# A change to a kernel

A Trainium2 kernel in Tile. Each change is traced through the code before it is run; then its result is given, and at the end why.

## The inputs

From the reference program:

~~~python
D_MODEL = 1024
BATCH = 1
SEQ = 512
DEPTH = 1
DEC_BATCH = 8
DEC_SEQ = 1
PAST_LEN = 2048
PAGE_SIZE = 128
D_MIX = D_MODEL
D_ATT = D_MIX // 2
D_SSM = D_MIX - D_ATT
HEAD_DIM = 64
N_ATT_HEADS = D_ATT // HEAD_DIM
SSM_HEAD_DIM = 64
N_SSM_HEADS = D_SSM // SSM_HEAD_DIM
N_SSM_GROUPS = 2
HEADS_PER_GROUP = N_SSM_HEADS // N_SSM_GROUPS
D_STATE = 128
CONV_W = 4
CONV_DIM = D_SSM + 2 * N_SSM_GROUPS * D_STATE
SSD_CHUNK = 128
Q_BLOCK = 128
D_FF = ((8 * D_MODEL // 3 + 127) // 128) * 128
FFN_RESIDUAL = 0.5
EPS = 1e-6
SPLITS = (D_ATT, 2 * D_ATT, 3 * D_ATT, 3 * D_ATT + N_ATT_HEADS,
          3 * D_ATT + N_ATT_HEADS + D_SSM, 3 * D_ATT + N_ATT_HEADS + D_SSM + CONV_DIM)
N_IN = SPLITS[-1] + N_SSM_HEADS
kernel_name = "hymba_fox_ssd_macaron_step"
F32 = jnp.float32
_first_inputs = setup_inputs
_narrow_inputs = setup_inputs
~~~

The reference program's inputs, by name, type and shape:

~~~text
x_prompt: float32 [1, 512, 1024]
x_sample: float32 [8, 1, 1024]
cache_k: float32 [1, 160, 128, 8, 64]
cache_v: float32 [1, 160, 128, 8, 64]
cache_logf: float32 [1, 160, 128, 8]
page_table: int32 [8, 16]
state_conv: float32 [1, 8, 3, 1024]
state_ssm: float32 [1, 8, 8, 64, 128]
ffn1_norm: float32 [1, 1024]
w_ffn1_in: float32 [1, 1024, 5632]
w_ffn1_out: float32 [1, 2816, 1024]
mix_norm: float32 [1, 1024]
w_in: float32 [1, 1024, 3088]
b_f: float32 [1, 8]
conv_w: float32 [1, 4, 1024]
conv_b: float32 [1, 1024]
dt_bias: float32 [1, 8]
a_log: float32 [1, 8]
d_skip: float32 [1, 8]
att_out_norm: float32 [1, 512]
ssm_out_norm: float32 [1, 512]
w_out: float32 [1, 1024, 1024]
ffn2_norm: float32 [1, 1024]
w_ffn2_in: float32 [1, 1024, 5632]
w_ffn2_out: float32 [1, 2816, 1024]
final_norm: float32 [1024]
~~~

## The kernel

This version passes the check below. Parts that the changes do not touch are left out, as marked.

~~~python
import numpy as np
import concourse.bass as bass
from concourse import mybir
F32 = mybir.dt.float32
F32R = mybir.dt.float32r
BF16 = mybir.dt.bfloat16
I32 = mybir.dt.int32
AF = mybir.ActivationFunctionType
ALU = mybir.AluOpType
AX = mybir.AxisListType
PSUM = bass.MemoryType.PSUM
T = 520
NP = 512
HF = 260
D = 1024
EPS = 1e-6
NEG = -1e30
PARTS = ((0, 8), (8, 16), (16, 22))
MTILES = (
    [("q", i) for i in range(4)] + [("fd", 0), ("k", 0), ("v", 0), ("k", 1), ("v", 1)]
    + [("c", 4), ("c", 5), ("c", 6), ("c", 7), ("k", 2), ("v", 2), ("c", 0), ("c", 1), ("c", 2), ("c", 3)]
    + [("k", 3), ("v", 3)] + [("z", i) for i in range(4)]
)
KRING = 5
KSP = (3,)
V_F1, V_MX, V_F2, V_FN, V_AT, V_SS, V_CW, V_CB, V_DS, V_N = 0, 8, 16, 24, 32, 36, 40, 72, 80, 84
C_ID, C_ON, C_MO, C_LA, C_LS, C_B4, C_MV, C_BO, C_HS, C_N = 0, 128, 256, 384, 512, 640, 644, 652, 656, 658
B_ID, B_MA, B_MS, B_SEL, B_N = 0, 128, 256, 384, 384 + 16 * 128
def shape_constants():
    f = np.zeros((128, C_N), np.float32)
    r = np.zeros((2, 16, 512), np.float32)
    p = np.arange(128)
    f[:, C_ID:C_ID + 128] = np.eye(128)
    f[:, C_ON:C_ON + 128] = 1.0
    hp, bq, gg, half = p // 32, p // 8 % 4, p // 2 % 4, p % 2
    same = (hp[:, None] == hp) & (bq[:, None] == bq) & (half[:, None] == half)
    f[:, C_MO:C_MO + 128] = same & (gg[:, None] < gg[None, :])
    f[127, C_LA:C_LA + 128] = 1.0
    for h in range(8):
# ... lines 40 to 42 left out
    r[1, 8:16, ::128] = 0.0
    f[:, C_B4:C_B4 + 4] = bq[:, None] == np.arange(4)
    f[:, C_MV:C_MV + 8] = (p % 8)[:, None] == np.arange(8)
    f[:, C_BO:C_BO + 4] = (p // 8 % 4)[:, None] == np.arange(4)
    f[:, C_HS:C_HS + 2] = (p // 64)[:, None] == np.arange(2)
    b = np.zeros((128, B_N), np.float32)
    b[:, B_ID:B_ID + 128] = np.eye(128)
    b[:, B_MA:B_MA + 128] = np.where(p[None, :] > p[:, None], NEG, 0.0)
    b[:, B_MS:B_MS + 128] = np.where(p[None, :] < p[:, None], NEG, 0.0)
    for i in range(16):
        for part in range(3):
            b[32 * part + i, B_SEL + i * 128:B_SEL + (i + 1) * 128] = -1.0 if i < 8 else 1.0
    i3 = np.stack([p, p % 32, 2 * hp + half], 1).astype(np.int32)
    return f, b.astype(mybir.dt.np(BF16)), i3, r
def layout(inp):
# ... lines 58 to 65 left out
    w = g["w_in"][0]
    fd = np.concatenate([w[:, 1536:1544], w[:, 3080:3088], np.zeros((D, 112), w.dtype)], 1)
    base = {"q": 0, "k": 512, "v": 1024, "z": 1544, "c": 2056}
    cols = [fd if t == "fd" else w[:, base[t] + 128 * i:base[t] + 128 * (i + 1)] for t, i in MTILES]
    out["wm"] = c(np.stack([a.reshape(8, 128, 128).transpose(1, 0, 2) for a in cols])).reshape(25, 128, 1024)
    out["wp"] = c(g["w_out"][0].reshape(8, 128, 8, 128).transpose(2, 1, 0, 3)).reshape(8, 128, 1024)
# ... lines 72 to 86 left out
    flat = pages.reshape(32, 4)
    lp = np.broadcast_to(pages[:, None, :, :, None, :], (2, 4, 4, 4, 2, 4)).transpose(1, 2, 3, 4, 0, 5).reshape(128, 8)
    out["pt"] = c(np.concatenate([np.broadcast_to(flat.reshape(1, 128), (128, 128)),
                                  np.repeat(flat.T, 32, axis=0), lp], 1).astype(np.int32))
# ... lines 91 to 94 left out
OUTS = {
# ... lines 96 to 98 left out
def unlayout(r):
    c = np.ascontiguousarray
    y = r["y"].reshape(D, T).T
    k, v = (r[n].reshape(512, T).T.reshape(T, 8, 64) for n in "kv")
    lf = r["lf"].T
    cp = r["cp"].transpose(2, 1, 0).reshape(3, 1024)
    cs = r["cs"].transpose(3, 2, 1, 0).reshape(8, 3, 1024)
    sp = r["sp"].T.reshape(8, 64, 128)
    ss = r["ss"].reshape(4, 2, 64, 8, 128).transpose(3, 0, 1, 2, 4).reshape(8, 8, 64, 128)
    return tuple(c(a) for a in (
        y[None, :NP], y[NP:, None], k[None, None, :NP], v[None, None, :NP], lf[None, None, :NP], cp[None, None],
        sp[None, None], k[None, NP:, None], v[None, NP:, None], lf[None, NP:, None], cs[None], ss[None]))
class Program:
    def __init__(self, nc, tc, a, dbg=None):
        self.nc, self.tc, self.a, self.dbg = nc, tc, a, dbg or {}
    def t2(self, name, dt=F32, shape=(128, 528)):
        return self.p2.tile(list(shape), dt, name=name, tag="t2")
    def s8(self, name, dt=F32):
        return self.p8.tile([128, 2048], dt, name=name, tag="s8")
    def w_load(self):
        n = self.w_next_load
        if n >= len(self.units):
            return
        self.w_next_load += 1
        ap, cols = self.units[n]
        raw = self.pw.tile([128, 1024], F32, name=f"wraw{n}", tag="raw", bufs=3)
        self.nc.sync.dma_start(raw[:, :cols], ap)
        self.w_raw[n] = raw
    def w_split(self):
        n = self.w_next_split
        if n >= len(self.units):
            return
        self.w_next_split += 1
        cols = self.units[n][1]
        raw = self.w_raw.pop(n)
        hi = self.pw.tile([128, 1024], F32R, name=f"whi{n}", tag="hi", bufs=2)
        lo = self.pw.tile([128, 1024], F32R, name=f"wlo{n}", tag="lo", bufs=2)
        self.nc.scalar.copy(hi[:, :cols], raw[:, :cols])
        self.nc.vector.tensor_sub(lo[:, :cols], raw[:, :cols], hi[:, :cols])
        self.w_ready[n] = (hi, lo)
        self.w_load()
    def w_take(self):
        n = self.w_next_take
        self.w_next_take += 1
        hi, lo = self.w_ready.pop(n)
        return hi, lo
    def w_start(self):
        a = self.a
        u = []
        for s in "12":
            for lo, hi in PARTS:
                for j in range(lo, hi):
                    u += [(a["wi" + s][2 * j], 1024), (a["wi" + s][2 * j + 1], 1024)]
                for m in range(8):
                    u.append((a["wo" + s][m][:, lo * 128:hi * 128], (hi - lo) * 128))
            if s == "1":
                u += [(a["wm"][m], 1024) for m in range(25)] + [(a["wp"][m], 1024) for m in range(8)]
        self.units = u
        self.w_raw, self.w_ready = {}, {}
        self.w_next_load = self.w_next_split = self.w_next_take = 0
    def mm3(self, out, w, k, x, c0, start, stop):
        hi, lo = w
        ks = slice(k * 128, (k + 1) * 128)
        xh, xl = x
        n = out.shape[-1]
        cs = slice(c0, c0 + n)
        mm = self.nc.tensor.matmul
        mm(out, lhsT=hi[:, ks], rhs=xh[:, cs], start=start, stop=False)
        mm(out, lhsT=hi[:, ks], rhs=xl[:, cs], start=False, stop=False)
        mm(out, lhsT=lo[:, ks], rhs=xh[:, cs], start=False, stop=stop)
    def split_x(self, k, gcol):
        nc = self.nc
        hi = self.t2(f"hh{gcol}_{k}", F32R)
        lo = self.t2(f"hl{gcol}_{k}", F32R)
        g = self.vec[:, gcol + k:gcol + k + 1]
        nc.scalar.activation(hi[:, :T], self.x[k][:, :T], AF.Copy, scale=g)
        nc.vector.scalar_tensor_tensor(lo[:, :T], self.x[k][:, :T], g, hi[:, :T], ALU.mult, ALU.subtract)
        self.h[k] = (hi, lo)
    def square_x(self, k):
        nc = self.nc
        if k == 0:
            self.acc = self.t2("acc")
            nc.scalar.activation(self.acc[:, :T], self.x[0][:, :T], AF.Square)
            return
        sq = self.t2("sq")
        nc.scalar.activation(sq[:, :T], self.x[k][:, :T], AF.Square)
        nc.gpsimd.tensor_add(self.acc[:, :T], self.acc[:, :T], sq[:, :T])
    def rsq(self, acc, n, ps, wide):
        nc = self.nc
        starts = [0, 128, 256, 384] + ([T - 128] if wide else [])
        nb = len(starts)
        m = self.pvs.tile([128, 3, 8], F32, name="rsqt")
        for i, c0 in enumerate(starts):
            nc.tensor.matmul(ps[:, i:i + 1], lhsT=acc[:, c0:c0 + 128], rhs=self.ones[:, 0:1], start=True, stop=True)
        ms, r, t = (m[:, i, :nb] for i in range(3))
        nc.vector.tensor_scalar(ms, ps[:, :nb], 1.0 / n, EPS, ALU.mult, ALU.add)
        self.inv_sqrt(r, t, ms, [128, nb])
        dg = self.t2("dg")
        for i in range(4):
            nc.vector.tensor_scalar_mul(dg[:, i * 128:(i + 1) * 128], self.ident, r[:, i:i + 1])
        nc.tensor.matmul(ps[:, :NP], lhsT=self.ones, rhs=dg[:, :NP], start=True, stop=True)
        if wide:
            nc.vector.tensor_scalar_mul(dg[:, NP:T], self.ident[:, 120:128], r[:, 4:5])
            nc.tensor.matmul(wide, lhsT=self.ones, rhs=dg[:, NP:T], start=True, stop=True)
    def inv_sqrt(self, r, t, ms, shape):
        nc = self.nc
        nc.gpsimd.tensor_tensor(r, ms, self.mhalf.to_broadcast(shape) if len(shape) == 2 else
                                self.mhalf.rearrange("p (a b) -> p a b", a=1).to_broadcast(shape), ALU.pow)
        nc.vector.tensor_mul(t, r, r)
        nc.vector.tensor_mul(t, t, ms)
        nc.vector.tensor_scalar(t, t, -0.5, 1.5, ALU.mult, ALU.add)
        nc.vector.tensor_mul(r, r, t)
    def ffn(self, after):
        nc = self.nc
        pm = self.pmm
        v2 = lambda t: t[:, :T].rearrange("p (a b) -> p a b", b=HF)
        r = None
        for part, (lo, hi) in enumerate(PARTS):
            hid = []
            for j in range(lo, hi):
                pair = []
                for gu in range(2):
                    w = self.w_take()
                    ps = pm.tile([128, 2, 512], F32, name="gu", tag="mm")
                    for k in range(8):
                        for f in range(2):
                            self.mm3(ps[:, f, :HF], w, k, self.h[k], f * HF, k == 0, k == 7)
                    self.w_split()
                    pair.append(ps)
                if r is None:
                    r = self.rsq_ffn()
                gt = self.t2("gt")
                nc.vector.tensor_mul(v2(gt), pair[0][:, :, :HF], v2(r))
                nc.scalar.activation(gt[:, :T], gt[:, :T], AF.Silu)
                s2 = self.t2("s2")
                nc.vector.tensor_mul(v2(s2), pair[1][:, :, :HF], v2(gt))
                hh = self.t2("hidh", F32R)
                hl = self.t2("hidl", F32R)
                nc.scalar.copy(hh[:, :T], s2[:, :T])
                nc.vector.tensor_sub(hl[:, :T], s2[:, :T], hh[:, :T])
                hid.append((hh, hl))
            last = part == len(PARTS) - 1
            for m in range(8):
                w = self.w_take()
                ps = pm.tile([128, 2, 512], F32, name="fo", tag="mm")
                nk = hi - lo
                for k in range(nk):
                    for f in range(2):
                        self.mm3(ps[:, f, :HF], w, k, hid[k], f * HF, k == 0, k == nk - 1)
                self.w_split()
                tmp = self.t2("fot")
                nc.vector.scalar_tensor_tensor(v2(tmp), ps[:, :, :HF], 0.5, v2(r), ALU.mult, ALU.mult)
                (nc.vector if last else nc.gpsimd).tensor_add(self.x[m][:, :T], self.x[m][:, :T], tmp[:, :T])
                if last:
                    after(m)
    def rsq_ffn(self):
        ps = self.pmm.tile([128, 2, 512], F32, name="ss", tag="mm")
        self.rsq(self.acc, D, ps[:, 0], ps[:, 1, 0:T - NP])
        r = self.t2("r")
        self.nc.scalar.copy(r[:, :NP], ps[:, 0])
        self.nc.scalar.copy(r[:, NP:T], ps[:, 1, 0:T - NP])
        return r
    def setup_cache(self):
        nc, a, pc = self.nc, self.a, self.pc
        pt = pc.tile([128, 168], I32, name="pt")
        ci = pc.tile([128, 3], I32, name="ci")
        nc.scalar.dma_start(pt, a["pt"])
        nc.scalar.dma_start(ci, a["ci"])
        ix = pc.tile([128, 168], I32, name="ix")
        for c0, c1, mul, col in ((0, 128, 128, 0), (128, 160, 32, 1), (160, 168, 8, 2)):
            nc.vector.tensor_scalar(ix[:, c0:c1], pt[:, c0:c1], mul, None, ALU.mult)
            nc.vector.tensor_tensor(ix[:, c0:c1], ix[:, c0:c1], ci[:, col:col + 1].to_broadcast([128, c1 - c0]), ALU.add)
        self.ix, self.ptr = ix, pt
        v16 = pc.tile([16, 3], F32, name="v16")
        nc.scalar.dma_start(v16, a["v16"])
        self.v16 = v16
        self.scv = pc.tile([128, 8, 4, 8], F32, name="scv")
        nc.scalar.dma_start(self.scv[:, :, 0:3, :], a["sc"].rearrange("p (c j b) -> p c j b", j=3, b=8))
        self.cwh = pc.tile([128, 40], F32, name="cwh")
        nc.vector.tensor_scalar_mul(self.cwh, self.vec[:, V_CW:V_CW + 40], 0.5)
        self.kv_t = {}
        self.kv_next = 0
        self.sm = {}
        ones_t = self.t2("onesr")
        nc.vector.memset(ones_t[:, :511], 1.0)
        for s in range(2):
            lf = self.t2(f"lf{s}")
            for j in range(4):
                nc.gpsimd.indirect_dma_start(
                    out=lf[:, j * 128:(j + 1) * 128], out_offset=None, in_=a["lc"],
                    in_offset=bass.IndirectOffsetOnAxis(ap=ix[:, 160 + 4 * s + j:161 + 4 * s + j], axis=0))
            ex = self.t2(f"ex{s}")
            nc.vector.memset(ex[:, 0:1], 0.0)
            nc.vector.tensor_tensor_scan(ex[:, 1:512], ones_t[:, :511], lf[:, 0:511], 0.0, ALU.mult, ALU.add)
            tot = pc.tile([128, 1], F32, name=f"tot{s}")
            nc.vector.tensor_add(tot, ex[:, 511:512], lf[:, 511:512])
            self.sm[s] = {"ex": ex, "tot": tot}
    def kv_load(self):
        n = self.kv_next
        if n >= 64:
            return
        self.kv_next += 1
        nc, a = self.nc, self.a
        t = self.s8(f"kv{n}")
        if n < 32:
            for j in range(4):
                if j in KSP:
                    pg = nc.sync.value_load(self.ptr[0:1, 4 * n + j:4 * n + j + 1], min_val=0, max_val=159)
                    nc.sync.dma_start(t[:, j * 512:(j + 1) * 512], a["kc"].rearrange("(a p) w -> a p w", p=128)[bass.ds(pg, 1)].rearrange("o p w -> p (o w)"))
                else:
                    nc.gpsimd.indirect_dma_start(
                        out=t[:, j * 512:(j + 1) * 512], out_offset=None, in_=a["kc"],
                        in_offset=bass.IndirectOffsetOnAxis(ap=self.ix[:, 4 * n + j:4 * n + j + 1], axis=0))
        else:
            nc.gpsimd.indirect_dma_start(
                out=t[:, :], out_offset=None, in_=a["vc"],
                in_offset=bass.IndirectOffsetOnAxis(ap=self.ix[:, 96 + n:97 + n], axis=0))
        self.kv_t[n] = t
    def small(self, name, shape):
        return self.psm.tile(list(shape), F32, name=name, tag=name)
    def bank(self, name, tag="a"):
        return self.pbg.tile([128, 512], F32, name=name, tag=tag, bufs={"a": 4, "att": 1, "smp": 1}[tag])
    def main_half(self, i, f):
# ... lines 322 to 325 left out
        ps = self.pmain.tile([128, 512], F32, name="mps", tag="m")
        for k in range(8):
            self.mm3(ps[:, :HF], self.mw, k, self.h[k], f * HF, k == 0, k == 7)
        if f == 1:
            self.w_split()
        if self.r is None:
            p0, p1 = self.bank("rs0"), self.bank("rs1")
            self.rsq(self.acc, D, p0, p1[:, 0:T - NP])
# ... lines 334 to 348 left out
        elif kind in "kv":
            d = self.k if kind == "k" else self.v
            if f == 0:
                d[t] = self.t2(f"{kind}{t}")
            nc.vector.tensor_mul(d[t][:, cs], ps[:, :HF], self.r[:, cs])
            if f == 1:
                nc.scalar.copy((self.ks if kind == "k" else self.vs)[:, t, :], d[t][:, NP:T])
                nc.sync.dma_start(a[kind][t], d[t][:, :T])
        elif kind == "fd":
            if f == 0:
                self.fd = self.t2("fd")
# ... lines 360 to 378 left out
    def fd_chain(self):
        nc, a = self.nc, self.a
        R = lambda t, n=T: t[:16, :n]
        w, e, z, z2, p = (self.t2("fd" + n) for n in ("w", "e", "z", "s", "p"))
        fd = self.fd
# ... lines 384 to 387 left out
        nc.scalar.activation(R(e), R(e), AF.Exp, scale=-1.0)
# ... lines 389 to 417 left out
    def selb(self, i):
        return self.cb[0:80, B_SEL + i * 128:B_SEL + (i + 1) * 128]
# ... lines 420 to 446 left out
    def vnat(self, hp):
        nc = self.nc
        ps = self.bank("vnp")
        for kt in range(4):
            nc.tensor.transpose(ps[:, kt * 128:(kt + 1) * 128], self.v[hp][:, kt * 128:(kt + 1) * 128], self.ident)
        t = self.t2(f"vn{hp}")
        nc.scalar.copy(t[:, :NP], ps)
        self.vn[hp] = t
# ... lines 455 to 464 left out
        ps = []
# ... lines 466 to 474 left out
    def att2(self, hp, qb):
        nc = self.nc
        out = []
        n = 128 * (qb + 1)
        for h, p in enumerate(self.ap.pop((hp, qb))):
            ps = self.bank(f"pt{h}")
            for kt in range(qb + 1):
                nc.tensor.transpose(ps[:, kt * 128:(kt + 1) * 128], p[:, kt * 128:(kt + 1) * 128], self.ident)
            t = self.t2(f"pT{h}")
            nc.scalar.copy(t[:, :n], ps[:, :n])
            out.append(t)
        self.apt[hp, qb] = out
# ... lines 487 to 492 left out
        for kt in range(qb + 1):
# ... lines 494 to 508 left out
        for hp in range(4):
# ... lines 510 to 522 left out
        ps = self.bank("offp")
# ... lines 524 to 533 left out
    def snew_step(self):
        nc = self.nc
        pr = self.small("pr", [128, 32])
        nc.vector.tensor_mul(pr, self.qs.rearrange("p a b -> p (a b)"), self.ks.rearrange("p a b -> p (a b)"))
        ps = self.bank("snp")
        self.sn = self.small("sn", [1, 2, 4, 4, 2])
        for h in range(2):
            nc.tensor.matmul(ps[0:1, h * 32:(h + 1) * 32], lhsT=self.cf[:, C_HS + h:C_HS + h + 1], rhs=pr, start=True, stop=True)
        for h in range(2):
            for s in range(2):
                src = ps[0:1, h * 32:(h + 1) * 32].rearrange("o (a c b) -> o a c b", a=4, c=2)
                nc.scalar.copy(self.sn[:, s, :, :, h], src[:, :, s, :])
# ... lines 546 to 549 left out
        ps = self.bank("rowp")
# ... lines 551 to 564 left out
    def sc2(self, s):
        nc, m = self.nc, self.sm[s]
        ps = self.bank("fp")
        nc.tensor.matmul(ps[:, 0:1], lhsT=m["f"], rhs=self.ones[0:1, 0:1], start=True, stop=True)
        f = self.small("fcol", [128, 1])
        nc.scalar.copy(f, ps[:, 0:1])
        nc.vector.tensor_scalar_mul(m["ex"][:, :NP], m["ex"][:, :NP], f)
    def fin(self, s):
        nc, m = self.nc, self.sm[s]
        sn = self.sn[:, s].rearrange("o a b h -> o (a b) h")
        u = self.small("fin", [1, 4, 16, 2])
        mt, al, en, L = (u[:, i] for i in range(4))
        nc.vector.tensor_max(mt, m["mm"], sn)
        nc.vector.tensor_sub(al, m["mm"], mt)
        nc.vector.tensor_sub(en, sn, mt)
        nc.scalar.activation(u[:, 1:3], u[:, 1:3], AF.Exp)
        nc.vector.tensor_mul(L, al, m["l32"])
        nc.vector.tensor_add(L, L, en)
        nc.vector.reciprocal(L, L)
        nc.vector.tensor_mul(al, al, L)
        nc.vector.tensor_mul(en, en, L)
        ps = self.bank("fnp")
        nc.tensor.matmul(ps[:, 0:64], lhsT=self.ones[0:1, :], rhs=u[:, 1:3].rearrange("o i q h -> o (i q h)"), start=True, stop=True)
        m["fb"] = self.small(f"fb{s}", [128, 2, 4, 4, 2])
        nc.scalar.copy(m["fb"].rearrange("p i a b h -> p (i a b h)"), ps[:, 0:64])
    def sc3(self, s):
        nc, m = self.nc, self.sm[s]
        if s == 0:
            self.pz = self.s8("pz")
            nc.gpsimd.memset(self.pz, 0.0)
        ps = self.bank("pzp")
        for e in range(4):
            nc.tensor.transpose(ps[:, e * 128:(e + 1) * 128], m["ex"][:, e:NP:4], self.ident)
        for e in range(4):
            for h in range(2):
                src = ps[:, e * 128:(e + 1) * 128].rearrange("p (a b g h) -> p h a b g", a=4, b=4, g=4)[:, h]
                dst = self.pz[:, :]
                dst = bass.AP(dst.tensor, dst.offset + e * 512 + h, [dst.ap[0], (2, 4), (40, 4), (128, 4)])
                (nc.scalar.copy if h else nc.vector.tensor_copy)(dst, src)
    def v_step(self, n):
# ... lines 605 to 615 left out
        if n % 16 == 15:
# ... lines 617 to 620 left out
            self.sm[s]["om"] = om
    def o_step(self, s):
        nc, m = self.nc, self.sm[s]
        ps = self.bank("osp")
        for hp in range(4):
            nc.tensor.matmul(ps[:, hp * 4:hp * 4 + 4], lhsT=m["om"][:, hp * 128:(hp + 1) * 128], rhs=self.cf[:, C_BO:C_BO + 4], start=True, stop=True)
        t = self.small("ot", [128, 4, 4])
        for h in range(2):
            rows = slice(64 * h, 64 * h + 64)
            o = self.atts[rows, 0:4, 4 * s:4 * s + 4]
            nc.vector.tensor_tensor(t[rows], ps[rows, 0:16].rearrange("p (a b) -> p a b", b=4), m["fb"][rows, 0, :, :, h], ALU.mult)
            nc.vector.tensor_tensor(o, m["fb"][rows, 1, :, :, h], self.vs[rows, :, 4 * s:4 * s + 4], ALU.mult)
        o = self.atts[:, 0:4, 4 * s:4 * s + 4]
        nc.vector.tensor_add(o, o, t)
    def fdT(self):
        nc = self.nc
        ps = self.bank("fdp")
# ... lines 638 to 644 left out
        ps2 = self.bank("aep")
        nc.tensor.matmul(ps2[:, 0:64], lhsT=self.cf[:, C_LA:C_LA + 128], rhs=self.nat[:, 1].rearrange("p c h -> p (c h)"), start=True, stop=True)
        for hp in range(4):
            lt = hc[:16, hp * 128:(hp + 1) * 128]
            nc.tensor.matmul(ps2[:, 64 + hp * 8:72 + hp * 8], lhsT=lt, rhs=self.lfdt[:16, NP:T], start=True, stop=True)
            nc.tensor.matmul(ps2[:, 96 + hp * 8:104 + hp * 8], lhsT=lt, rhs=self.sci[:16, NP:T], start=True, stop=True)
        ae = ps2[:, 0:64].rearrange("p (c h) -> p c h", h=16)[:, :, 8:16]
        self.dend = self.small("dend", [128, 4, 8])
        self.dece = self.small("dece", [128, 4, 8])
        self.nega = self.small("nega", [128, 4, 8])
        nc.vector.tensor_tensor(self.dend, ae, self.nat[:, 1, :, 8:16], ALU.subtract)
        nc.scalar.activation(self.dend, self.dend, AF.Exp)
        nc.scalar.activation(self.dece, ae, AF.Exp)
        nc.vector.tensor_scalar_mul(self.nega, self.nat[:, 1, :, 8:16], -1.0)
        self.dtb, self.dab = self.small("dtb", [128, 4, 8]), self.small("dab", [128, 4, 8])
        nc.scalar.copy(self.dtb.rearrange("p a b -> p (a b)"), ps2[:, 64:96])
        nc.scalar.activation(self.dab.rearrange("p a b -> p (a b)"), ps2[:, 96:128], AF.Exp)
    def xT(self, c):
        nc = self.nc
        ps = self.bank("xtp")
        for i in range(4):
            nc.tensor.transpose(ps[:, i * 128:(i + 1) * 128], self.xc[i][:, c * 128:(c + 1) * 128], self.ident)
        t = self.t2(f"xdt{c}")
        v = lambda z: z.rearrange("p (h d) -> p h d", d=64)
        bc = lambda z: z.rearrange("p (h o) -> p h o", o=1).to_broadcast([128, 8, 64])
        nc.vector.tensor_tensor(v(t[:, :NP]), v(ps), bc(self.nat[:, 0, c, 8:16]), ALU.mult)
        self.xdt[c] = t
    def bT(self, g):
        nc = self.nc
        ps = self.bank("btp")
        for c in range(4):
            nc.tensor.transpose(ps[:, c * 128:(c + 1) * 128], self.xc[4 + g][:, c * 128:(c + 1) * 128], self.ident)
        t = self.t2(f"bn{g}")
        nc.scalar.copy(t[:, :NP], ps)
        self.bn[g] = t
    def st(self, c):
        nc = self.nc
        v = lambda z: z.rearrange("p (h d) -> p h d", d=64)
        bc = lambda z: z.rearrange("p (h o) -> p h o", o=1).to_broadcast([128, 8, 64])
        xd = self.t2("xdd")
        nc.vector.tensor_tensor(v(xd[:, :NP]), v(self.xdt[c][:, :NP]), bc(self.dend[:, c]), ALU.mult)
        ps = self.bank("stp")
        for g in range(2):
            nc.tensor.matmul(ps[:, g * 256:(g + 1) * 256], lhsT=self.bn[g][:, c * 128:(c + 1) * 128], rhs=xd[:, g * 256:(g + 1) * 256], start=True, stop=True)
        h = self.t2(f"hst{c}")
        if c == 0:
            nc.scalar.copy(h[:, :NP], ps)
        else:
            nc.vector.tensor_tensor(v(h[:, :NP]), v(self.hs[c - 1][:, :NP]), bc(self.dece[:, c]), ALU.mult)
            nc.vector.tensor_add(h[:, :NP], ps, h[:, :NP])
        self.hs[c] = h
        if c == 3:
            nc.sync.dma_start(self.a["sp"], h[:, :NP])
    def gT(self, g):
        nc = self.nc
        ps = self.bank("gp")
        for c in range(4):
            cs = slice(c * 128, (c + 1) * 128)
            nc.tensor.matmul(ps[:, cs], lhsT=self.xc[4 + g][:, cs], rhs=self.xc[6 + g][:, cs], start=True, stop=True)
        t = self.t2(f"g{g}")
        nc.scalar.copy(t[:, :NP], ps)
        self.gm[g] = t
    def eh(self, h):
        nc = self.nc
        g = h // 4
        x, y = self.bank("ax"), self.bank("ay")
        nc.tensor.matmul(x, lhsT=self.selb(8 + h), rhs=self.parts, start=True, stop=True)
        nc.tensor.matmul(y, lhsT=self.selb(8 + h), rhs=self.parts, start=True, stop=False)
        ms = self.cb[:, B_MS:B_MS + 128].rearrange("p (o t) -> p o t", o=1).to_broadcast([128, 4, 128])
        nc.tensor.matmul(y, lhsT=self.cb[:, B_ID:B_ID + 128], rhs=ms, start=False, stop=True)
        e1, e = self.t2(f"e1_{h}"), self.t2(f"e_{h}")
        nc.scalar.activation(e1[:, :NP], x, AF.Exp)
        for c in range(4):
            cs = slice(c * 128, (c + 1) * 128)
            nc.scalar.activation(e[:, cs], y[:, cs], AF.Exp, bias=self.nega[:, c, h:h + 1])
        nc.vector.tensor_mul(e1[:, :NP], e1[:, :NP], self.xc[6 + g][:, :NP])
        nc.vector.tensor_mul(e[:, :NP], e[:, :NP], self.gm[g][:, :NP])
        self.e1[h], self.e[h] = e1, e
    def yh(self, hp):
        nc = self.nc
        yb = self.bank("yps")
        for c in range(4):
            cs = slice(c * 128, (c + 1) * 128)
            for j in range(2):
                h = 2 * hp + j
                o = yb[64 * j:64 * j + 64, cs]
                nc.tensor.matmul(o, lhsT=self.xdt[c][:, h * 64:(h + 1) * 64], rhs=self.e[h][:, cs], start=True, stop=(c == 0))
            if c:
                for j in range(2):
                    h = 2 * hp + j
                    o = yb[64 * j:64 * j + 64, cs]
                    nc.tensor.matmul(o, lhsT=self.hs[c - 1][:, h * 64:(h + 1) * 64], rhs=self.e1[h][:, cs], start=False, stop=True)
        x = self.xc[hp]
        nc.vector.scalar_tensor_tensor(x[:, :NP], x[:, :NP], self.vec[:, V_DS + hp:V_DS + hp + 1], yb, ALU.mult, ALU.add)
    def gate(self, hp):
        x = self.xc[hp]
        self.nc.vector.scalar_tensor_tensor(x[:, :NP], x[:, :NP], 0.5, self.sz[hp][:, :NP], ALU.mult, ALU.mult)
        self.square_out(hp // 2, x)
    def ssm_bc(self):
        nc = self.nc
        ps = self.bank("bcp")
        nc.tensor.transpose(ps[:32, :128], self.sc8[:, 4:8, :].rearrange("p c b -> p (c b)"), self.ident)
        t = self.t2("bct")
        nc.scalar.copy(t[:32, :128], ps[:32, :128])
        self.bct = t
        nc.vector.tensor_mul(self.xds, self.sc8[:, 0:4, :], self.dtb)
    def ssm_bcast(self, g, bh):
        nc = self.nc
        out = []
        for i in range(2):
            r0 = i * 16 + g * 8 + bh * 4
            f, b = self.t2("flat"), self.t2(f"bc{i}")
            nc.sync.dma_start(f[0:1, :NP].rearrange("o (b n) -> o b n", n=128), self.bct[r0:r0 + 4, :128])
            nc.gpsimd.partition_broadcast(b[:, :NP], f[0:1, :NP])
            out.append(b)
        self.bcs = out
    def ssm_u(self, hp, bh):
        nc, a = self.nc, self.a
        H, W = self.t2("sH"), self.t2("sW")
        bcb, bcc = (t[:, :NP] for t in self.bcs)
        ds = slice(bh * 512, (bh + 1) * 512)
        bs = slice(4 * bh, 4 * bh + 4)
        nc.sync.dma_start(H[:, :NP], a["s0"][hp][:, ds])
        v = lambda t: t.rearrange("p (b n) -> p b n", n=128)
        cc = lambda t: t[:, hp, bs].rearrange("p (b o) -> p b o", o=1).to_broadcast([128, 4, 128])
        H, W = H[:, :NP], W[:, :NP]
        nc.gpsimd.tensor_tensor(v(H), v(H), cc(self.dab), ALU.mult)
        nc.vector.tensor_tensor(v(W), v(bcb), cc(self.xds), ALU.mult)
        nc.gpsimd.tensor_add(H, H, W)
        nc.sync.dma_start(a["ss"][hp][:, ds], H)
        nc.vector.tensor_mul(W, H, bcc)
        nc.vector.tensor_reduce(self.ys[:, hp, bs], v(W), AX.X, ALU.add)
    def ssm_out(self):
        nc = self.nc
        t = self.small("yst", [128, 4, 8])
        ds = self.vec[:, V_DS:V_DS + 4].rearrange("p (a o) -> p a o", o=1).to_broadcast([128, 4, 8])
        nc.vector.tensor_tensor(t, self.sc8[:, 0:4, :], ds, ALU.mult)
        nc.vector.tensor_add(t, t, self.ys)
        for hp in range(4):
            nc.vector.scalar_tensor_tensor(self.atts[:, 4 + hp, :], t[:, hp, :], 0.5, self.sz[hp][:, NP:T], ALU.mult, ALU.mult)
    def square_out(self, key, t):
        nc = self.nc
        sq = self.t2("osq")
        nc.scalar.activation(sq[:, :NP], t[:, :NP], AF.Square)
        if key in self.oacc:
            nc.vector.tensor_add(self.oacc[key][:, :NP], self.oacc[key][:, :NP], sq[:, :NP])
        else:
            self.oacc[key] = sq
    def out_norm(self, key, tiles, gcol, n, i0):
        nc = self.nc
        ps = self.bank("ons")
        self.rsq(self.oacc[key], n, ps, None)
        for i, t in enumerate(tiles):
            nc.vector.scalar_tensor_tensor(t[:, :NP], t[:, :NP], self.vec[:, gcol + i:gcol + i + 1], ps, ALU.mult, ALU.mult)
            hi, lo = self.t2(f"mh{i0 + i}", F32R), self.t2(f"ml{i0 + i}", F32R)
            nc.scalar.copy(hi[:, :NP], t[:, :NP])
            nc.vector.tensor_sub(lo[:, :NP], t[:, :NP], hi[:, :NP])
            self.mixed[i0 + i] = (hi, lo)
    def out_norm_sample(self):
        nc = self.nc
        sx = self.t2("sx")
        sq, r = (sx[:, i * 64:(i + 1) * 64].rearrange("p (c b) -> p c b", b=8) for i in range(2))
        nc.vector.tensor_mul(sq, self.atts, self.atts)
        ps = self.bank("sns")
        nc.tensor.matmul(ps[:, :64], lhsT=self.ones, rhs=sq.rearrange("p c b -> p (c b)"), start=True, stop=True)
        ms, t = self.small("sms", [128, 3, 8]), self.small("smt", [128, 3, 8])
        for g, (c0, c1, n) in enumerate(((0, 4, 512), (4, 6, 256), (6, 8, 256))):
            nc.vector.tensor_reduce(ms[:, g, :], ps[:, c0 * 8:c1 * 8].rearrange("p (c b) -> p b c", b=8), AX.X, ALU.add)
            nc.vector.tensor_scalar(ms[:, g, :], ms[:, g, :], 1.0 / n, EPS, ALU.mult, ALU.add)
        self.inv_sqrt(r[:, 0:3, :], t, ms, [128, 3, 8])
        g = self.vec[:, V_AT:V_AT + 8].rearrange("p (c o) -> p c o", o=1).to_broadcast([128, 8, 8])
        nc.vector.tensor_tensor(sq, self.atts, g, ALU.mult)
        for g, (c0, c1) in enumerate(((0, 4), (4, 6), (6, 8))):
            rb = r[:, g:g + 1, :].to_broadcast([128, c1 - c0, 8])
            nc.vector.tensor_tensor(sq[:, c0:c1, :], sq[:, c0:c1, :], rb, ALU.mult)
        for i in range(8):
            hi, lo = self.mixed[i]
            nc.scalar.copy(hi[:, NP:T], sq[:, i, :])
            nc.vector.tensor_sub(lo[:, NP:T], sq[:, i, :], hi[:, NP:T])
    def mixer(self):
        nc, tc = self.nc, self.tc
        self.r = None
        self.q, self.k, self.v, self.vn, self.xc, self.sz = {}, {}, {}, {}, {}, {}
        self.ap, self.apt, self.att, self.xdt, self.bn, self.hs, self.gm, self.e, self.e1 = ({} for _ in range(9))
        self.mixed, self.oacc = {}, {}
        with (
            tc.tile_pool(name="pmain", bufs=2, space=PSUM, reuse_waits="tile") as self.pmain,
            tc.tile_pool(name="pbg", bufs=1, space=PSUM, reuse_waits="tile") as self.pbg,
        ):
            self.qz = self.s8("qz")
            nc.gpsimd.memset(self.qz, 0.0)
            sm = self.small
            self.qs, self.ks, self.vs, self.xds, self.ys = (sm(n, [128, 4, 8]) for n in ("qs", "ks", "vs", "xds", "ys"))
            self.atts = sm("atts", [128, 8, 8])
            self.sc8, self.cpo = sm("sc8", [128, 8, 8]), sm("cpo", [128, 8, 3])
            spill = self.pd.tile([8, 128, T], F32, name="spill")
            for k in range(8):
                nc.sync.dma_start(spill[k], self.x[k][:, :T])
            self.x = None
            self.schedule()
            self.x = [self.t2(f"xr{k}") for k in range(8)]
            for k in range(8):
                nc.sync.dma_start(self.x[k][:, :T], spill[k])
        h, self.h = self.mixed, [None] * 8
        with tc.tile_pool(name="pout", bufs=4, space=PSUM, reuse_waits="tile") as pm:
            v2 = lambda t: t[:, :T].rearrange("p (a b) -> p a b", b=HF)
            for m in range(8):
                w = self.w_take()
                ps = pm.tile([128, 2, 512], F32, name="op", tag="mm")
# ... lines 854 to 860 left out
    def schedule(self):
        S, end = {}, {}
        def add(name, cost, fn, deps, lat=3.0, prio=0):
            S[name] = (cost, fn, deps, lat, prio)
        kt = lambda kind, i: f"m{MTILES.index((kind, i))}.1"
        add("fdT", 2.0, self.fdT, [kt("fd", 0)], lat=6.0, prio=2)
        add("off", 1.0, self.off_step, [kt("fd", 0)], prio=3)
        add("snew", 0.5, self.snew_step, [kt("k", 3)], prio=3)
        for n in range(32):
            add(f"K{n}", 0.95, lambda n=n: self.k_step(n), [kt("q", 3)] + ([f"K{n-1}"] if n else []), lat=0.0, prio=1)
            add(f"V{n}", 0.95, lambda n=n: self.v_step(n), ["K31", f"sc3{n // 16}"] + ([f"V{n-1}"] if n else []), lat=0.0, prio=1)
        for s in range(2):
            add(f"sc1{s}", 0.5, lambda s=s: self.sc1(s), [f"K{16 * s + 15}", "off"], lat=5.0, prio=1)
            add(f"sc2{s}", 0.5, lambda s=s: self.sc2(s), [f"sc1{s}"], prio=1)
            add(f"sc3{s}", 1.0, lambda s=s: self.sc3(s), [f"sc2{s}", "K31"] + (["V15"] if s else []), lat=5.0, prio=1)
            add(f"fin{s}", 0.2, lambda s=s: self.fin(s), [f"sc1{s}", "snew"], lat=1.0, prio=1)
            add(f"o{s}", 0.9, lambda s=s: self.o_step(s), [f"V{16 * s + 15}", f"fin{s}"], prio=1)
        u = [(hp, qb) for hp in range(4) for qb in range(4)]
        for i, (hp, qb) in enumerate(u):
            d = [kt("q", hp), kt("k", hp), kt("fd", 0)] + ([f"T{u[i-1][0]}.{u[i-1][1]}"] if i else [])
            add(f"S{hp}.{qb}", 0.45 * (qb + 1) + 0.5, lambda hp=hp, qb=qb: self.att1(hp, qb), d, lat=4.0, prio=2)
            d = [f"S{hp}.{qb}"] + ([f"P{u[i-1][0]}.{u[i-1][1]}"] if i else [])
            add(f"T{hp}.{qb}", 0.14 * (qb + 1), lambda hp=hp, qb=qb: self.att2(hp, qb), d, lat=2.0, prio=2)
            add(f"P{hp}.{qb}", 0.22 * (qb + 1), lambda hp=hp, qb=qb: self.att3(hp, qb), [f"T{hp}.{qb}", f"vn{hp}"], prio=2)
        for hp in range(4):
            add(f"vn{hp}", 0.3, lambda hp=hp: self.vnat(hp), [kt("v", hp)], prio=3)
        for c in range(4):
            add(f"xT{c}", 0.3, lambda c=c: self.xT(c), [kt("c", 3), "fdT"], prio=2)
            add(f"st{c}", 0.9, lambda c=c: self.st(c), [f"xT{c}", "bT0", "bT1"] + ([f"st{c-1}"] if c else []), prio=2)
        for g in range(2):
            add(f"bT{g}", 0.3, lambda g=g: self.bT(g), [kt("c", 4 + g)], prio=2)
            add(f"gT{g}", 0.9, lambda g=g: self.gT(g), [kt("c", 6 + g)], prio=2)
        add("bc", 0.2, self.ssm_bc, [kt("c", 3), "fdT"], prio=2)
        prev = "bc"
        for g in range(2):
            for bh in range(2):
                add(f"sb{g}{bh}", 0.0, lambda g=g, bh=bh: self.ssm_bcast(g, bh), [prev], lat=4.0, prio=2)
                prev = f"sb{g}{bh}"
                for i in range(2):
                    add(f"su{2 * g + i}{bh}", 0.0, lambda hp=2 * g + i, bh=bh: self.ssm_u(hp, bh), [prev], lat=4.0, prio=2)
                    prev = f"su{2 * g + i}{bh}"
        add("so", 0.0, self.ssm_out, [prev] + [kt("z", i) for i in range(4)], prio=2)
        for h in range(8):
            add(f"E{h}", 0.7, lambda h=h: self.eh(h), [f"gT{h // 4}", "fdT"] + ([f"Y{(h - 2) // 2}"] if h >= 2 else []), lat=4.0, prio=2)
        for hp in range(4):
            add(f"Y{hp}", 1.8, lambda hp=hp: self.yh(hp), [f"E{2 * hp}", f"E{2 * hp + 1}", "st3"], prio=2)
            add(f"g{hp}", 0.0, lambda hp=hp: self.gate(hp), [f"Y{hp}", kt("z", hp)], prio=2)
        add("na", 1.0, lambda: self.out_norm("a", [self.att[i] for i in range(4)], V_AT, 512, 0), ["P3.3"])
        for g in range(2):
            add(f"ns{g}", 1.0, lambda g=g: self.out_norm(g, [self.xc[2 * g], self.xc[2 * g + 1]], V_SS + 2 * g, 256, 4 + 2 * g),
                [f"g{2 * g}", f"g{2 * g + 1}"])
        add("nx", 0.3, self.out_norm_sample, ["o0", "o1", "so", "na", "ns0", "ns1"])
        for i in range(25):
            for f in range(2):
                prev = [f"m{i}.0"] if f else ([f"m{i-1}.1"] if i else [])
                add(f"m{i}.{f}", 2.7, lambda i=i, f=f: self.main_half(i, f), prev, lat=4.0, prio=-1)
        t, log = 0.0, []
        arrive = {n: 0.0 for n in range(KRING)}
        last = [0.0]
        todo = set(S)
        cand = {}
        while todo:
            best = None
            for n in todo:
                cost, fn, deps, lat, prio = S[n]
                if any(d in todo for d in deps):
                    continue
                ready = max([end[d] + S[d][3] for d in deps] + [0.0])
                if n[0] in "KV" and n[1:].isdigit():
                    ready = max(ready, arrive[int(n[1:]) + (32 if n[0] == "V" else 0)])
                if prio < 0:
                    ready = 0.0
                key = (max(ready, t), -prio, ready, n)
                if best is None or key < best[0]:
                    best = (key, n)
            (start, _, _, _), n = best
# ... lines 937 to 940 left out
            end[n] = t
            log.append((round(start, 1), n))
            todo.remove(n)
            if n[0] in "KV" and n[1:].isdigit():
                j = int(n[1:]) + (32 if n[0] == "V" else 0) + KRING
                last[0] = max(last[0] + 3.1, t + 4.0)
                arrive[j] = last[0]
        if self.dbg.get("log"):
            print(log)
    def run(self):
        nc, tc, a = self.nc, self.tc, self.a
        with (
            tc.tile_pool(name="const", bufs=1) as pc,
            tc.tile_pool(name="p2", bufs=56) as self.p2,
            tc.tile_pool(name="p8", bufs=6) as self.p8,
            tc.tile_pool(name="pw", bufs=2) as self.pw,
            tc.tile_pool(name="psm", bufs=1) as self.psm,
            tc.tile_pool(name="pvs", bufs=2) as self.pvs,
            tc.tile_pool(name="pd", bufs=1, space=bass.MemoryType.DRAM) as self.pd,
        ):
            self.w_start()
            self.pc = pc
            self.vec = pc.tile([128, V_N], F32, name="vec")
            self.cf = pc.tile([128, C_N], F32, name="cf")
            self.cb = pc.tile([128, B_N], BF16, name="cb")
            self.mhalf = pc.tile([128, 1], F32, name="mhalf")
            nc.vector.memset(self.mhalf, -0.5)
            self.ones = self.cf[:, C_ON:C_ON + 128]
            self.ident = self.cf[:, C_ID:C_ID + 128]
            self.x = [self.t2(f"x{k}") for k in range(8)]
            self.h = [None] * 8
            nc.scalar.dma_start(self.vec, a["vec"])
            for k in range(8):
                nc.scalar.dma_start(self.x[k][:, :T], a["xT"][k])
                if k in (0, 2, 4):
                    self.w_load()
            nc.scalar.dma_start(self.cf, a["cf"])
            nc.scalar.dma_start(self.cb, a["cb"])
            for k in range(8):
                self.split_x(k, V_F1)
                if k == 0:
                    self.w_split()
                if k == 3:
                    self.w_split()
                self.square_x(k)
            self.setup_cache()
            for _ in range(KRING):
                self.kv_load()
            def to_mix(m):
                self.split_x(m, V_MX)
                self.square_x(m)
            def to_end(m):
                self.square_x(m)
            with tc.tile_pool(name="pmm", bufs=4, space=PSUM, reuse_waits="tile") as self.pmm:
                self.ffn(to_mix)
                if "x1" in a:
                    for k in range(8):
                        nc.sync.dma_start(a["x1"][k], self.x[k][:, :T])
                    return
            self.mixer()
            if "x2" in a:
                for k in range(8):
                    nc.sync.dma_start(a["x2"][k], self.x[k][:, :T])
                return
            with tc.tile_pool(name="pmm2", bufs=4, space=PSUM, reuse_waits="tile") as self.pmm:
                self.ffn(to_end)
                r = self.rsq_ffn()
                for k in range(8):
                    o = self.t2("yo")
                    nc.vector.scalar_tensor_tensor(o[:, :T], self.x[k][:, :T], self.vec[:, V_FN + k:V_FN + k + 1], r[:, :T], ALU.mult, ALU.mult)
                    nc.sync.dma_start(a["y"][k], o[:, :T])
def kernel(**inputs):
# ... lines 1013 to 1018 left out
    for n, v in arrays.items():
        a[n[3:]] = nc.dram_tensor(n, v.shape, mybir.dt.from_np(v.dtype), kind="ExternalInput").ap()
    for n, s in OUTS.items():
        a[n] = nc.dram_tensor("out_" + n, s, F32, kind="ExternalOutput").ap()
# ... lines 1023 to 1027 left out
~~~

## The check

Each version is built for the chip and then run in the instruction-level simulator with its race detector on. The run must end, and the outputs must be finite and agree with the reference within bounds. A version can fail by a data race, a semaphore race, a deadlock, NaN or inf, wrong values, a read of memory that it has not written, or a refusal by the build. The simulator fills memory that was never written with NaN and refuses most reads of bytes that still belong to an earlier tile. Tile gives a tile its slot at its first write; tiles of one tag take their slots in the order in which the code first writes them, while other ready work may be reordered; a deadlock over slots is found when the kernel is built.

## Change 1, to the kernel above

~~~diff
--- before.py
+++ after.py
@@ -17,9 +17,9 @@
 NEG = -1e30
 PARTS = ((0, 8), (8, 16), (16, 22))
 MTILES = (
-    [("q", i) for i in range(4)] + [("fd", 0), ("k", 0), ("v", 0), ("k", 1), ("v", 1)]
-    + [("c", 4), ("c", 5), ("c", 6), ("c", 7), ("k", 2), ("v", 2), ("c", 0), ("c", 1), ("c", 2), ("c", 3)]
-    + [("k", 3), ("v", 3)] + [("z", i) for i in range(4)]
+    [("q", i) for i in range(4)] + [("fd", 0), ("k", 0), ("v", 0)]
+    + [("c", 4), ("c", 5), ("c", 6), ("c", 7), ("k", 1), ("v", 1), ("c", 0), ("c", 1), ("c", 2), ("c", 3)]
+    + [("k", 2), ("v", 2), ("k", 3), ("v", 3)] + [("z", i) for i in range(4)]
 )
 KRING = 5
 KSP = (3,)
@@ -202,13 +202,12 @@
             nc.tensor.matmul(wide, lhsT=self.ones, rhs=dg[:, NP:T], start=True, stop=True)
     def inv_sqrt(self, r, t, ms, shape):
         nc = self.nc
-        nc.gpsimd.tensor_tensor(r, ms, self.mhalf.to_broadcast(shape) if len(shape) == 2 else
-                                self.mhalf.rearrange("p (a b) -> p a b", a=1).to_broadcast(shape), ALU.pow)
+        nc.gpsimd.tensor_tensor(r, ms, self.mhalf[:shape[0]].to_broadcast(shape), ALU.pow)
         nc.vector.tensor_mul(t, r, r)
         nc.vector.tensor_mul(t, t, ms)
         nc.vector.tensor_scalar(t, t, -0.5, 1.5, ALU.mult, ALU.add)
         nc.vector.tensor_mul(r, r, t)
-    def ffn(self, after):
+    def ffn(self, after, early=None):
         nc = self.nc
         pm = self.pmm
         v2 = lambda t: t[:, :T].rearrange("p (a b) -> p a b", b=HF)
@@ -237,6 +236,8 @@
                 nc.scalar.copy(hh[:, :T], s2[:, :T])
                 nc.vector.tensor_sub(hl[:, :T], s2[:, :T], hh[:, :T])
                 hid.append((hh, hl))
+                if early is not None and j == 3:
+                    early()
             last = part == len(PARTS) - 1
             for m in range(8):
                 w = self.w_take()
@@ -757,20 +758,22 @@
             nc.sync.dma_start(f[0:1, :NP].rearrange("o (b n) -> o b n", n=128), self.bct[r0:r0 + 4, :128])
             nc.gpsimd.partition_broadcast(b[:, :NP], f[0:1, :NP])
             out.append(b)
-        self.bcs = out
-    def ssm_u(self, hp, bh):
+        self.bcs[g, bh] = out
+    def ssm_u(self, hp, g, bh):
         nc, a = self.nc, self.a
         H, W = self.t2("sH"), self.t2("sW")
-        bcb, bcc = (t[:, :NP] for t in self.bcs)
+        bcb, bcc = (t[:, :NP] for t in self.bcs[g, bh])
         ds = slice(bh * 512, (bh + 1) * 512)
         bs = slice(4 * bh, 4 * bh + 4)
         nc.sync.dma_start(H[:, :NP], a["s0"][hp][:, ds])
         v = lambda t: t.rearrange("p (b n) -> p b n", n=128)
         cc = lambda t: t[:, hp, bs].rearrange("p (b o) -> p b o", o=1).to_broadcast([128, 4, 128])
         H, W = H[:, :NP], W[:, :NP]
-        nc.gpsimd.tensor_tensor(v(H), v(H), cc(self.dab), ALU.mult)
+        for b in range(4):
+            hb = H[:, b * 128:(b + 1) * 128]
+            nc.scalar.activation(hb, hb, AF.Copy, scale=self.dab[:, hp, 4 * bh + b:4 * bh + b + 1])
         nc.vector.tensor_tensor(v(W), v(bcb), cc(self.xds), ALU.mult)
-        nc.gpsimd.tensor_add(H, H, W)
+        nc.vector.tensor_add(H, H, W)
         nc.sync.dma_start(a["ss"][hp][:, ds], H)
         nc.vector.tensor_mul(W, H, bcc)
         nc.vector.tensor_reduce(self.ys[:, hp, bs], v(W), AX.X, ALU.add)
@@ -803,19 +806,24 @@
     def out_norm_sample(self):
         nc = self.nc
         sx = self.t2("sx")
-        sq, r = (sx[:, i * 64:(i + 1) * 64].rearrange("p (c b) -> p c b", b=8) for i in range(2))
+        sq = sx[:, 0:64].rearrange("p (c b) -> p c b", b=8)
+        m = self.pvs.tile([8, 3, 3], F32, name="nxt")
+        dg = self.pvs.tile([8, 3, 8], F32, name="nxd")
+        ms, r, t = (m[:, i, :] for i in range(3))
         nc.vector.tensor_mul(sq, self.atts, self.atts)
         ps = self.bank("sns")
-        nc.tensor.matmul(ps[:, :64], lhsT=self.ones, rhs=sq.rearrange("p c b -> p (c b)"), start=True, stop=True)
-        ms, t = self.small("sms", [128, 3, 8]), self.small("smt", [128, 3, 8])
         for g, (c0, c1, n) in enumerate(((0, 4, 512), (4, 6, 256), (6, 8, 256))):
-            nc.vector.tensor_reduce(ms[:, g, :], ps[:, c0 * 8:c1 * 8].rearrange("p (c b) -> p b c", b=8), AX.X, ALU.add)
-            nc.vector.tensor_scalar(ms[:, g, :], ms[:, g, :], 1.0 / n, EPS, ALU.mult, ALU.add)
-        self.inv_sqrt(r[:, 0:3, :], t, ms, [128, 3, 8])
+            for c in range(c0, c1):
+                nc.tensor.matmul(ps[:8, g:g + 1], lhsT=sq[:, c, :], rhs=self.ones[:, 0:1], start=(c == c0), stop=(c == c1 - 1))
+            nc.vector.tensor_scalar(ms[:, g:g + 1], ps[:8, g:g + 1], 1.0 / n, EPS, ALU.mult, ALU.add)
+        self.inv_sqrt(r, t, ms, [8, 3])
+        for g in range(3):
+            nc.vector.tensor_scalar_mul(dg[:, g, :], self.ident[:8, :8], r[:, g:g + 1])
+        nc.tensor.matmul(ps[:, 8:32], lhsT=self.ones[:8, :], rhs=dg.rearrange("p g b -> p (g b)"), start=True, stop=True)
         g = self.vec[:, V_AT:V_AT + 8].rearrange("p (c o) -> p c o", o=1).to_broadcast([128, 8, 8])
         nc.vector.tensor_tensor(sq, self.atts, g, ALU.mult)
         for g, (c0, c1) in enumerate(((0, 4), (4, 6), (6, 8))):
-            rb = r[:, g:g + 1, :].to_broadcast([128, c1 - c0, 8])
+            rb = ps[:, 8 + 8 * g:16 + 8 * g].rearrange("p (o b) -> p o b", o=1).to_broadcast([128, c1 - c0, 8])
             nc.vector.tensor_tensor(sq[:, c0:c1, :], sq[:, c0:c1, :], rb, ALU.mult)
         for i in range(8):
             hi, lo = self.mixed[i]
@@ -826,7 +834,7 @@
         self.r = None
         self.q, self.k, self.v, self.vn, self.xc, self.sz = {}, {}, {}, {}, {}, {}
         self.ap, self.apt, self.att, self.xdt, self.bn, self.hs, self.gm, self.e, self.e1 = ({} for _ in range(9))
-        self.mixed, self.oacc = {}, {}
+        self.mixed, self.oacc, self.bcs = {}, {}, {}
         with (
             tc.tile_pool(name="pmain", bufs=2, space=PSUM, reuse_waits="tile") as self.pmain,
             tc.tile_pool(name="pbg", bufs=1, space=PSUM, reuse_waits="tile") as self.pbg,
@@ -891,15 +899,14 @@
             add(f"bT{g}", 0.3, lambda g=g: self.bT(g), [kt("c", 4 + g)], prio=2)
             add(f"gT{g}", 0.9, lambda g=g: self.gT(g), [kt("c", 6 + g)], prio=2)
         add("bc", 0.2, self.ssm_bc, [kt("c", 3), "fdT"], prio=2)
-        prev = "bc"
+        prev = ["bc"]
         for g in range(2):
             for bh in range(2):
-                add(f"sb{g}{bh}", 0.0, lambda g=g, bh=bh: self.ssm_bcast(g, bh), [prev], lat=4.0, prio=2)
-                prev = f"sb{g}{bh}"
+                add(f"sb{g}{bh}", 0.0, lambda g=g, bh=bh: self.ssm_bcast(g, bh), [prev[-3] if len(prev) > 3 else "bc"], lat=4.0, prio=2)
                 for i in range(2):
-                    add(f"su{2 * g + i}{bh}", 0.0, lambda hp=2 * g + i, bh=bh: self.ssm_u(hp, bh), [prev], lat=4.0, prio=2)
-                    prev = f"su{2 * g + i}{bh}"
-        add("so", 0.0, self.ssm_out, [prev] + [kt("z", i) for i in range(4)], prio=2)
+                    add(f"su{2 * g + i}{bh}", 0.0, lambda hp=2 * g + i, g=g, bh=bh: self.ssm_u(hp, g, bh), [f"sb{g}{bh}", prev[-2] if len(prev) > 2 else "bc"], lat=5.0, prio=2)
+                    prev.append(f"su{2 * g + i}{bh}")
+        add("so", 0.0, self.ssm_out, prev[1:] + [kt("z", i) for i in range(4)], prio=2)
         for h in range(8):
             add(f"E{h}", 0.7, lambda h=h: self.eh(h), [f"gT{h // 4}", "fdT"] + ([f"Y{(h - 2) // 2}"] if h >= 2 else []), lat=4.0, prio=2)
         for hp in range(4):
@@ -983,16 +990,17 @@
                 if k == 3:
                     self.w_split()
                 self.square_x(k)
-            self.setup_cache()
-            for _ in range(KRING):
-                self.kv_load()
+            def early():
+                self.setup_cache()
+                for _ in range(KRING):
+                    self.kv_load()
             def to_mix(m):
                 self.split_x(m, V_MX)
                 self.square_x(m)
             def to_end(m):
                 self.square_x(m)
             with tc.tile_pool(name="pmm", bufs=4, space=PSUM, reuse_waits="tile") as self.pmm:
-                self.ffn(to_mix)
+                self.ffn(to_mix, early)
                 if "x1" in a:
                     for k in range(8):
                         nc.sync.dma_start(a["x1"][k], self.x[k][:, :T])
~~~

### Trace

1. The hunks, in the diff's order.
   - `MTILES`: the same 25 names; (k,1), (v,1), (k,2), (v,2) move behind `c` tiles. It feeds `wm` in `layout`, the main loop and `kt`.
   - `inv_sqrt`: the exponent operand becomes `self.mhalf[:shape[0]].to_broadcast(shape)`.
   - `ffn`: new argument `early`, called at `j == 3`.
   - `ssm_bcast`, `ssm_u`: pairs kept in `self.bcs[g, bh]`; the decay multiply moves from GpSimd to four ScalarE activations, the add to VectorE. Tag t2.
   - `out_norm_sample`: sums moved to TensorE; tiles `nxt` [8,3,3] and `nxd` [8,3,8] in `pvs`; PSUM columns 0:3 and 8:32 of `sns`; `sms`, `smt` go.
   - `mixer`: `self.bcs = {}`.
   - `schedule`: new dependencies of `sb`, `su`, `so`.
   - `run`: `setup_cache` and five `kv_load` move into `early`.

2. `MTILES` counts 4 + 3 + 4 + 2 + 4 + 2 + 2 + 4 = 25, as `range(25)` and `reshape(25, 128, 1024)` need. New indices: q 0-3, fd 4, k0 5, v0 6, c4-c7 7-10, k1 11, v1 12, c0-c3 13-16, k2 17, v2 18, k3 19, v3 20, z 21-24. Weights and lookups both come from the list, so no matrix is mispaired.

3. Does a consumer rely on an order that moved? `snew` names only k3 and reads all of `ks` and `qs`; k0 to k2 stand at 5, 11, 17, before 19, and the `m` chain is serial. `bc` names c3 (16) and reads `sc8[:, 4:8]`, from c4-c7 (7-10), which are earlier. The `S` units name q, k and fd, and `vn` names its v. `xT` names c3, with c0-c2 before it.

4. `o_step` reads `self.vs` for all four hp but has no dependency on v3. Can it be emitted before m20.1? `o0` needs `fin0`, which needs `snew`, which needs m19.1. If m19.1 ends at time t, `snew` is ready at t+4, `fin` no sooner than t+7.5, `o` no sooner than t+8.7. m20.0 and m20.1 take 2.7 each and are always ready. The key is `max(ready, t)`, so they fill t to t+5.4 unless other ready work keeps PE taken. Attention units alternate latencies of 4 and 2, leaving gaps. Separately, V15 needs load 47: after K0 near 25, loads come 3.1 apart, so V15 cannot come before about 155. k3 and v3 keep indices 19 and 20, so this margin is about what it was. Not proven from the list alone, since the clock-advance lines of `schedule` are omitted, but no line moves toward failure.

5. `inv_sqrt`: for `rsq`, `mhalf[:128]` is [128,1] broadcast to [128,nb], as before. For the new caller it is [8,1] to [8,3], matching `r` and `ms`, which are `m[:, i, :]` of [8,3,3]. All are SBUF, so GpSimd touches no PSUM.

6. `early`: the PARTS are 0-8, 8-16, 16-22, so `j == 3` occurs once, in part 0. The second call `self.ffn(to_end)` leaves it None, so nothing is set up twice. First readers of `ix`, `cwh`, `scv`, `sm`, `kv_t` all sit in the mixer, after the first `ffn`. `self.vec`, read by `cwh`, is loaded before. `kv_next = 0` is set before the five `kv_load` calls. `value_load` reads `ptr` after its DMA is written, and the DMA is in the same call.

7. t2 slots around `early`: x 8, h 16, r 1, hid 8, then `onesr`, `lf0`, `ex0`, `lf1`, `ex1`, with gt, s2 and dying acc/dg: about 43. At the end of part 0: 8 + 16 + 1 + 16 + 2 (ex) plus a few temporaries, below 56. In the last part hid holds 12 and the old h pairs have been read for the last time before the m loop writes 16 new ones: 8 + 12 + 16 + 1 + 2 + few = about 43. s8 takes five of six, then `qz` is the sixth, as before.

8. `sb`/`su` by hand. `prev = ["bc"]`: sb00 waits bc; su00 waits sb00, bc; su10 waits sb00, bc. `prev` has length 3, so sb01 waits bc. su01 waits sb01 and `prev[-2]` = su00; su11 waits su10. Length 5: sb10 waits `prev[-3]` = su10; su20 waits sb10, su01. Last: su31 waits sb11 and su30. Every `su` waits on its own `sb`, so `self.bcs[g, bh]` exists. `so` waits `prev[1:]`, all eight. `self.bcs` is reset in `mixer` before `schedule`.

9. Does keeping two pairs deadlock t2? At most two pairs are live: sb10 follows su10 (pair 00 already read by su00 and su10), sb11 follows su11. That is two tiles above the old scheme, plus a possible extra sH/sW, during a span just after c3 at m16. The total cannot be formed: `fd_chain`, `att1`, and `main_half` are partly omitted. A risk remains, with no printed line that closes a cycle.

10. `ssm_u` operands: `hb` is a [128,128] SBUF slice, in place; `scale=self.dab[:, hp, 4*bh+b : +1]` is [128,1], the same form as `split_x`. For hp = 3, bh = 1, b = 3 the index is 7, the last of 8. It equals the old broadcast `cc(self.dab)`. `dab` is written in `fdT`, an ancestor through `bc`. The VectorE add then reads SBUF only; Tile supplies the cross-engine waits.

11. `out_norm_sample` sums: `lhsT=sq[:, c, :]` is [128,8], `rhs` is [128,1], output `ps[:8, g:g+1]` is [8,1]: row b receives the sum over partitions, accumulated over c. Groups: c 0-3, 4-5, 6-7. Does the next `start` spoil an earlier column? The Trainium skill's PSUM page says `first_mm` clears bits over the bank, not data, and each group has finished before the next begins; the columns are disjoint. The VectorE read between groups shares the bank, and Tile serializes same-bank pairs of two engines.

12. The second product: `dg[b', g, b]` = ident[b',b]·r[b',g]; summing over 8 partitions with ones gives r[b,g] on all 128 partitions at column 8 + 8g + b. `dg` is wholly written by three multiplies before it is read. `ps[:, 8:32]` is 24 columns, as is `dg`. Its reader `rb` takes 8+8g:16+8g, last 24:32, all written. VectorE gets one PSUM input, `rb`, beside `sq` in SBUF, which the Trainium skill's PSUM page permits. `sq` is overwritten with `atts*g` only after the matmuls read it, an order Tile tracks.

13. Space: `pvs` gains two small tags with two buffers, 36 and 96 bytes of payload each, 264 bytes in all; `psm` loses 192. Growth is near 72 bytes before padding. The total is unformable because `sc1` and `fdT` allocations are omitted.

14. Weighing. Operands, indices and numerics of every changed line close. The riskiest new access is the second matmul into the `sns` bank with the PSUM broadcast read by VectorE; `nc.tensor.matmul(ps[:, 8:32], ...)` writes every column that `rb` reads. The remaining risks are the shift of t2 lifetimes under the reordered schedule and a few bytes of SBUF; neither shows a failure in the printed lines. The forecast is a pass.

Verdict before the run: it passes the check (chance of passing: 80 in 100).

### Result

The version read memory that it had not written, or went out of bounds.

~~~text
RuntimeError: Attempt to read data for sbuf tensor vs_4334 (id: 415) accessed memory that's partially uninitialized
~~~

## Trying a fix

The message names `vs`: a read met bytes that no instruction had written. `main_half` fills one slice `[:, t, :]` per v matrix at `f == 1`, the last in `m20.1`. The printed reader is `o_step`, which takes all four slices, yet `o{s}` names only `V{16 * s + 15}` and `fin{s}`; these imply `m19.1` through `snew`, never `m20.1`. Step 4 saw this gap and relied on timing: 8.7 against 5.4, so 3.3 of ready work before `m20.1` loses the race. Main halves rank below ready work, and the new `MTILES` puts k2, v2, k3, v3 together at 17 to 20, likely piling attention units there. A repair must order `o_step` after v3; naming it in both `o` units holds under any `MTILES` that lists v3 after v0 to v2, while restoring the list would only restore luck.

~~~diff
--- before.py
+++ after.py
@@ -883,5 +883,5 @@
             add(f"sc3{s}", 1.0, lambda s=s: self.sc3(s), [f"sc2{s}", "K31"] + (["V15"] if s else []), lat=5.0, prio=1)
             add(f"fin{s}", 0.2, lambda s=s: self.fin(s), [f"sc1{s}", "snew"], lat=1.0, prio=1)
-            add(f"o{s}", 0.9, lambda s=s: self.o_step(s), [f"V{16 * s + 15}", f"fin{s}"], prio=1)
+            add(f"o{s}", 0.9, lambda s=s: self.o_step(s), [f"V{16 * s + 15}", f"fin{s}", kt("v", 3)], prio=1)
         u = [(hp, qb) for hp in range(4) for qb in range(4)]
         for i, (hp, qb) in enumerate(u):
~~~

The name `m20.1` now precedes both `o` units, and the serial main chain brings v0 to v2 before it, so all slices of `vs` are written. No cycle arises, since the main chain depends on nothing else and only `nx` waits on `o0` and `o1`. A later `o0` keeps `om` live slightly longer. Of the other risks, t2 lifetimes under the reordered schedule weigh most, and the early failure may have hidden a wrong value. Chance of passing: 85 in 100.

The patched version passed the check.

The pass confirms that naming `kt("v", 3)` in both `o` units removes the failed read; the patched version was not run on a chip. The patch cures the fault and keeps the whole change. It gives up only the freedom to emit an `o` unit before `m20.1`, an emission that could not be right. That attention units piled up before `m20.1` remains a guess, since the clock lines of `schedule` are left out, and no hunk was tested alone. The figure 3.3 above is too low: a unit is emitted when it is picked, so what counts is the start of `m20.1`, t+2.7 plus the other work before it. If the left-out lines advance the clock by each unit's cost, it takes about 6.0 of such work, `snew` and `fin` included, for an `o` unit ready at t+8.7 to go first.

## Why change 1 failed

The rule that decides the case comes from the code: a declared dependency fixes the order in which units are emitted, and Tile orders only accesses it sees in program order, so a read emitted before its write has nothing to wait for. The original kernel lacked the same edge; only the emission order that its estimated costs gave protected it.

On a chip. Not run there. The fault in the code would do harm there too.

The trace in hindsight. Step 4 found the missing dependency and closed it wrongly. It wrote that the halves fill "t to t+5.4 unless other ready work keeps PE taken", then met that exception only with the gaps that the attention latencies leave. The printed key makes it the normal case, since ready background work goes before a main half. It also argued that "k3 and v3 keep indices 19 and 20, so this margin is about what it was"; an unchanged index fixes neither emission time nor the background load around it.

The bound "about 155" gave no comfort either. With 2.7 per half, `m0.0` to `m19.1` cost 108 alone. The 32 K steps add 30.4, V0 to V14 add 14.25, and two head pairs of attention add 20.2. The sum, 172.85, lies beyond the estimated arrival, so V15 can precede `m20.1`. The latency chain to t+8.7 is arithmetically right.

The claim "no line moves toward failure" was false: the `MTILES` hunk moves (k,1), (v,1), (k,2) and (v,2) later, and with them the attention units that need them, closer to `m20.1`. The `sb` and `su` units have cost 0.0 and do not bear on this order. Step 3 listed consumers and left `o_step` to that faulty margin. Step 14 then dropped the gap that step 4 had called not proven from its remaining risks. Step 6 was wrong, harmlessly, that the first readers of `ix` sit in the mixer: `setup_cache` and `kv_load` read it inside `early`. The patched version replaces the margin with a named dependency.

To carry over. When a change reorders a list-scheduled kernel, check that each unit's declared dependencies cover every slice its body reads. A gap held only by cost estimates, with main work at lowest priority, counts as open.
